# A change to a kernel

A Trainium2 kernel in Tile for eight cores. Each change is traced through the code before it is run; then its result is given, and at the end why.

## The inputs

From the reference program:

~~~python
D_MODEL = 1024
BATCH = 1
SEQ = 512
DEPTH = 2
N_EVEN = (DEPTH + 1) // 2
N_ODD = DEPTH // 2
NORM_EPS = 1e-6
D_FF = 4 * D_MODEL
LRU_WIDTH = D_MODEL // 2
LRU_BLOCKS = 8
LRU_BLOCK = LRU_WIDTH // LRU_BLOCKS
CONV_WIDTH = 4
LRU_C = 8.0
RWKV_WIDTH = D_MODEL // 2
RWKV_HEAD = 64
RWKV_HEADS = RWKV_WIDTH // RWKV_HEAD
DECAY_LORA = 64
AAA_LORA = 64
GATE_LORA = 128
RWKV_LN_EPS = 64e-5
RWKV_COLS = 3 * RWKV_WIDTH + DECAY_LORA + AAA_LORA + GATE_LORA
AB_IN = 2 * LRU_WIDTH + RWKV_COLS
RET_HEADS = 4
RET_QK = D_MODEL
RET_V = 2 * D_MODEL
RET_DK = RET_QK // RET_HEADS
RET_DV = RET_V // RET_HEADS
RET_CHUNK = 128
RET_EPS = 1e-6
ROPE_BASE = 10000.0
RET_IN = 2 * RET_QK + 2 * RET_V
kernel_name = "hybrid_rglru_rwkv7_retention_trunk"
~~~

The reference program's inputs, by name, type and shape, before any split over the cores:

~~~text
x: bfloat16 [1, 512, 1024]
norm_mix_pre: bfloat16 [2, 1024]
norm_mix_post: bfloat16 [2, 1024]
norm_ffn_pre: bfloat16 [2, 1024]
norm_ffn_post: bfloat16 [2, 1024]
ffn_w_in: bfloat16 [2, 1024, 4096]
ffn_w_out: bfloat16 [2, 4096, 1024]
ab_w_in: bfloat16 [1, 1024, 2816]
ab_w_out: bfloat16 [1, 1024, 1024]
lru_conv_w: bfloat16 [1, 4, 512]
lru_conv_b: bfloat16 [1, 512]
lru_wa: bfloat16 [1, 8, 64, 64]
lru_ba: bfloat16 [1, 512]
lru_wx: bfloat16 [1, 8, 64, 64]
lru_bx: bfloat16 [1, 512]
lru_lambda: bfloat16 [1, 512]
rwkv_mu: bfloat16 [1, 1792]
rwkv_w0: bfloat16 [1, 512]
rwkv_w2: bfloat16 [1, 64, 512]
rwkv_a0: bfloat16 [1, 512]
rwkv_a2: bfloat16 [1, 64, 512]
rwkv_g2: bfloat16 [1, 128, 512]
rwkv_k_k: bfloat16 [1, 512]
rwkv_k_a: bfloat16 [1, 512]
rwkv_r_k: bfloat16 [1, 512]
rwkv_ln_w: bfloat16 [1, 512]
rwkv_ln_b: bfloat16 [1, 512]
ret_w_in: bfloat16 [1, 1024, 6144]
ret_w_out: bfloat16 [1, 2048, 1024]
~~~

## The kernel

This version passes the check below. Parts that the changes do not touch are left out, as marked.

~~~python
import numpy as np
import concourse.bass as bass
from concourse import mybir
AF = mybir.ActivationFunctionType
OP = mybir.AluOpType
BF = mybir.dt.bfloat16
F32 = mybir.dt.float32
AX = mybir.AxisListType
RG = [list(range(8))]
ALL = ("core_a", "core_b", "hbm")
try:
    import ml_dtypes
    NPBF = ml_dtypes.bfloat16
except ImportError:
    import jax.numpy as _jnp
    NPBF = _jnp.bfloat16
def input_shard_spec():
    v = (None, ALL)
    return {
        "ffn_w_in": (None, None, ALL),
        "ffn_w_out": (None, ALL, None),
        "lru_conv_w": (None, None, ALL),
# ... lines 23 to 46 left out
    same = (s // 64) == (t // 64)
# ... lines 48 to 57 left out
    cst = np.concatenate([mu_strict, mu_incl, ml_strict, eye, -eye, blk, shup, shdn, cen], axis=1)
    rot = np.concatenate([cos, sin], axis=1)
    return cst.astype(NPBF), rot.astype(NPBF), dm.astype(NPBF)
def kernel(tc, ins, outs):
    nc = tc.nc
    out = outs[0]
    V, S, G, PE = nc.vector, nc.scalar, nc.gpsimd, nc.tensor
# ... lines 65 to 69 left out
    with tc.sbuf_pool(name="sb", bufs=1) as pool, tc.psum_pool(name="ps", bufs=8) as pp:
# ... lines 71 to 73 left out
        def T(shape, dt=F32, tag=None, bufs=1, main=False):
            cnt[0] += 1
            n = tag or ("t%d" % cnt[0])
            return (pool if main else cur[0]).tile(list(shape), dt, name="%s_%d" % (n, cnt[0]), tag=n, bufs=bufs)
        def P(shape=(128, 512), dt=F32):
            cnt[0] += 1
            return pp.tile(list(shape), dt, name="p%d" % cnt[0], tag="ps")
        pid = nc.sync.partition_id()
        pid_a = nc.scalar.partition_id()
        def table(name):
            tc.keep_in_program_order(nc.scalar.preload_act_table_set(name))
        LNEXP, TANH = "natural_log_exp_and_others", "exp_and_others"
# ... lines 86 to 89 left out
        cst = T([128, 1152], BF, main=True)
        MUS, MUI, MLS = cst[:, 0:128], cst[:, 128:256], cst[:, 256:384]
        EYE, NEYE, BLK = cst[:, 384:512], cst[:, 512:640], cst[:, 640:768]
        SHUP, SHDN = cst[:, 768:896], cst[:, 896:1024]
        CEN = cst[:, 1024:1152]
# ... lines 95 to 105 left out
        MR, MK, MV, MDW, MDA, MDG = 13, 14, 15, 16, 17, 18
# ... lines 107 to 117 left out
        def load_w(o, base):
            nc.sync.dma_start(out=abw[:, :, o:o + 64], in_=wsrc[:, :, bass.ds(pid * 64 + base, 64)])
# ... lines 120 to 137 left out
        xo = T([64, 1024], BF)
        nc.sync.dma_start(out=xo[:], in_=ins["x"][0, bass.ds(pid * 64, 64), :])
        abo = T([128, 8, 1024], BF, main=True)
        for hh in range(2):
# ... lines 142 to 149 left out
        def load_ffn(l):
            nc.sync.dma_start(out=fi[l][:], in_=ins["ffn_w_in"][l, :, :].rearrange("(k p) c -> p k c", p=128))
            nc.sync.dma_start(out=fo[l][:], in_=ins["ffn_w_out"][l, :, :].rearrange("(k p) c -> p k c", p=128))
# ... lines 153 to 172 left out
        order.__enter__()
        def warm(n, w=512):
            pw_ = P()
            for i in range(n):
                PE.matmul(pw_[:, 0:w], ones[:], wones[:, 0:w], start=True, stop=True)
# ... lines 178 to 183 left out
        EPS, LNEPS, C15, LQ, LH, TINY = [kc[:, j:j + 1] for j in range(6)]
# ... lines 185 to 196 left out
        junk2 = T([128, 1024], BF)
# ... lines 198 to 223 left out
        for hh in range(2):
# ... lines 225 to 228 left out
        def vc(i):
            return vec[:, i:i + 1]
# ... lines 231 to 246 left out
        def group(col):
            ps = P()
            for kt in range(8):
                for hh in range(2):
                    PE.matmul(ps[hh * 64:hh * 64 + 64, 0:259], abw[:, kt, col:col + 64],
                              xT[:, kt, hh * 256:hh * 256 + 259], start=(kt == 0), stop=(kt == 7))
            return ps
        def mix(ps, mi, dt=F32):
            t1 = T([128, 256], tag="mixt", bufs=3)
            act(t1[:], ps[:, 3:259], AF.Copy, scale=om[:, mi - MR:mi - MR + 1])
            o = T([128, 256], dt)
            V.scalar_tensor_tensor(o[:], ps[:, 2:258], vc(mi), t1[:], OP.mult, OP.add)
            return o
        def half_mm(wi, rhs):
            ps = P()
            for hh in range(2):
                hs = slice(hh * 64, hh * 64 + 64)
                PE.matmul(ps[hs, 0:256], w2[hs, wi, :], rhs[hs, :], start=True, stop=True)
            return ps
        def t2(ap):
            return ap.rearrange("p (j t) -> p j t", j=2)
# ... lines 268 to 270 left out
        for hh in range(2):
# ... lines 272 to 284 left out
        L = T([128, 256])
# ... lines 286 to 313 left out
        for hh in range(2):
# ... lines 315 to 317 left out
            t1 = T([128, 256], tag="mixt", bufs=3)
            act(t1[:], psd[:, 1:257], AF.Copy, scale=om[:, 5:6])
            dg = T([128, 256])
            V.scalar_tensor_tensor(dg[:], psd[:, 0:256], vc(MDG), t1[:], OP.mult, OP.add)
            dgs.append(dg)
            if hh == 0:
                act(eN[:], Lr[:], AF.Exp, scale=-1.0)
                pr = half_mm(2, cvb)
                pi = half_mm(3, cvb)
                Tr = T([128, 256])
                act(Tr[:], pr[:, 0:256], AF.Tanh, scale=0.5, bias=hv[:, BA:BA + 1])
                Ti = T([128, 256])
                act(Ti[:], pi[:, 0:256], AF.Tanh, scale=0.5, bias=hv[:, BX:BX + 1])
                act(dg[:], dg[:], AF.Tanh, scale=0.5)
        act(eX[:], Lx[:], AF.Exp)
        kx = mix(group(64), MK)
        act(eP[:], Lr[:], AF.Exp)
        kk2 = T([128, 256], BF)
        T2 = T([128, 256])
        agt = T([128, 256])
        act(dgs[1][:], dgs[1][:], AF.Tanh, scale=0.5)
        act(kk2[:], kx[:], AF.Square, scale=vc(KK))
        rx = mix(group(0), MR)
        act(T2[:], Tr[:], AF.Tanh, scale=cc[:, 0:1], bias=cc[:, 0:1])
        act(agt[:], ag2[:], AF.Tanh, scale=0.7978845608028654)
        pk = P()
# ... lines 344 to 346 left out
        for hh in range(2):
            G.tensor_scalar(sdg[:, hh * 256:(hh + 1) * 256], dgs[hh][:], 0.5, 0.5, OP.mult, OP.add)
        kkr = T([128, 256])
        V.tensor_scalar(kkr[:], kx[:], vc(KK), None, OP.mult)
# ... lines 351 to 356 left out
        kp = T([128, 256])
        V.tensor_scalar(kp[:], aa[:], vc(KA), oka[:], OP.mult, OP.add)
        V.tensor_tensor(kp[:], kp[:], kx[:], OP.mult)
        gel = T([128, 256])
        V.scalar_tensor_tensor(gel[:], agt[:], 1.0, agx[:], OP.add, OP.mult)
        iu = T([128, 256])
        V.scalar_tensor_tensor(iu[:], Ti[:], 1.0, cva[:], OP.add, OP.mult)
        act(kn[:], kn[:], AF.Ln, scale=float(2.0 ** 30))
        act(kn[:], kn[:], AF.Exp, scale=-0.5, bias=C15)
        kt_ = T([128, 256], BF)
        V.tensor_tensor(kt_[:], kp[:], eN[:], OP.mult)
        ZR = T([128, 2, 2, 128], BF)
        V.tensor_tensor(ZR[:, :, 1, :], t2(rx[:]), t2(eP[:]), OP.mult)
        bt = T([128, 256], BF)
        V.tensor_tensor(bt[:], bf_[:], kn[:], OP.mult)
        V.tensor_tensor(ZR[:, :, 0, :], t2(zf[:]), t2(kn[:]), OP.mult)
        rkb = T([128, 256], BF)
        V.scalar_tensor_tensor(rkb[:], rx[:], vc(RK), kp[:], OP.mult, OP.mult)
        la, lb = T([128, 256]), T([128, 256])
        act(la[:], T2[:], AF.Ln, scale=2.0, bias=TINY)
        act(lb[:], T2[:], AF.Ln, bias=1.0)
        G.tensor_tensor(la[:], la[:], lb[:], OP.subtract)
        aL = T([128, 256])
        act(aL[:], Tr[:], AF.Exp, scale=cc[:, 1:2], bias=cc[:, 1:2])
        psg = P((128, 2, 2, 64))
        for hh in range(2):
            for j in range(2):
                PE.matmul(psg[:, hh, j, :], sdg[:, hh * 256 + j * 128:hh * 256 + (j + 1) * 128], g2[:], start=True, stop=True)
        pt = P((128, 3, 2, 128), BF)
        psv = P((128, 2, 128))
        for j in range(2):
            PE.matmul(psv[:, j, :], vx[:, j * 128:(j + 1) * 128], CEN, start=True, stop=True)
        def tok_t(n, src):
            for j in range(2):
                PE.transpose(pt[:, n, j, :], src[:, j * 128:(j + 1) * 128], EYE)
        tok_t(0, vx)
        warm(12, 128)
        tok_t(2, kt_)
        warm(12, 128)
        tok = T([128, 4, 2, 2, 64], BF)
        act(tok[:, 3].rearrange("p b c d -> p b (c d)"), psv[:], AF.Copy)
        MZR = cst[:, 0:256].rearrange("p (a t) -> p a t", a=2).unsqueeze(1).to_broadcast([128, 2, 2, 128])
        MLB = MLS.unsqueeze(1).to_broadcast([128, 2, 128])
        BT = T([128, 2, 2, 2, 128], BF)
        KT = T([128, 2, 2, 2, 128], BF)
        A0_ = T([128, 2, 2, 128], BF)
        psB, psK, psA = [P((128, 2, 2, 128)) for _ in range(2)], [P((128, 2, 2, 128)) for _ in range(2)], [P((128, 2, 128)) for _ in range(2)]
        def pair_mm(dst, lhs, rhs):
            for j in range(2):
                for hh in range(2):
                    hs = slice(hh * 64, hh * 64 + 64)
                    js = slice(j * 128, j * 128 + 128)
                    PE.matmul(dst[hh][:, j], lhs(hs, js, j), rhs(hs, js, j), start=True, stop=True)
        pair_mm(psB, lambda hs, js, j: bt[hs, js], lambda hs, js, j: ZR[hs, j, :, :])
        pair_mm(psA, lambda hs, js, j: ZR[hs, j, 0, :], lambda hs, js, j: bt[hs, js])
        pair_mm(psK, lambda hs, js, j: kt_[hs, js], lambda hs, js, j: ZR[hs, j, :, :])
        tok_t(1, bt)
        act(tok[:, 0:3].rearrange("p a b c d -> p (a b c d)"), pt[:].rearrange("p a b c -> p (a b c)"), AF.Copy)
        MUB = MUS.unsqueeze(1).to_broadcast([128, 2, 128])
        MIB = MUI.unsqueeze(1).to_broadcast([128, 2, 128])
        for hh in range(2):
            V.tensor_tensor(BT[:, hh, :, 0, :], psB[hh][:, :, 0, :], MUB, OP.mult)
            V.tensor_tensor(A0_[:, hh], psA[hh][:], MLB, OP.mult)
        for hh in range(2):
            V.tensor_tensor(KT[:, hh], psK[hh][:], MZR, OP.mult)
        for hh in range(2):
            V.tensor_tensor(BT[:, hh, :, 1, :], psB[hh][:, :, 1, :], MIB, OP.mult)
        D = T([128, 4])
        dd = T([128, 4])
        V.tensor_tensor(dd[:, 1:4], Lm[:, 1:4], Lm[:, 0:3], OP.subtract)
        le = T([128, 2], F32)
        V.tensor_tensor(le[:, 0:1], L[:, 255:256], Lm[:, 3:4], OP.subtract)
        leh = T([128, 2], BF)
        V.tensor_copy(leh[:, 0:1], le[:, 0:1])
        V.tensor_tensor(le[:, 1:2], le[:, 0:1], leh[:, 0:1], OP.subtract)
        V.tensor_copy(leh[:, 1:2], le[:, 1:2])
        psX = [P((128, 2, 128)) for _ in range(2)]
        X = [T([128, 2, 128], BF, tag="X%d" % hh, bufs=2) for hh in range(2)]
        def evac_x(hh, dst):
            act(dst, psX[hh][:], AF.Copy)
        AT = [BT[:, hh, :, 0, :] for hh in range(2)]
        AN = [A0_[:, hh] for hh in range(2)]
        for p in range(6):
            nAT, nAN = [], []
            if p < 5:
                for hh in range(2):
                    pn = P((128, 2, 2, 128))
                    for j in range(2):
                        PE.matmul(pn[:, 0, j, :], AN[hh][:, j], AT[hh][:, j], start=True, stop=True)
                        PE.matmul(pn[:, 1, j, :], AT[hh][:, j], AN[hh][:, j], start=True, stop=True)
                    ap_ = T([128, 2, 2, 128], BF, tag="pow%d" % hh, bufs=2)
                    if hh == 0:
                        V.tensor_copy(ap_[:], pn[:])
                    else:
                        act(ap_[:], pn[:], AF.Copy)
                    nAT.append(ap_[:, 0])
                    nAN.append(ap_[:, 1])
            if p == 0:
                for hh in range(2):
                    hs = slice(hh * 64, hh * 64 + 64)
                    for j in range(2):
                        PE.matmul(psX[hh][:, j, 0:64], ZR[hs, j, 0, :], NEYE[hs, hh * 64:hh * 64 + 64], start=(j == 0), stop=True, skip_group_check=True)
                        PE.matmul(psX[hh][:, j, 64:128], KT[:, hh, j, 0, :], tok[:, 3, j, hh, :], start=False, stop=True, skip_group_check=True)
            for hh in range(2):
                evac_x(hh, X[hh][:])
            for hh in range(2):
                for j in range(2):
                    PE.matmul(psX[hh][:, j, :], AT[hh][:, j], X[hh][:, j], start=False, stop=True, skip_group_check=True)
            warm(2, 128)
            X = [T([128, 2, 128], BF, tag="X%d" % hh, bufs=2) for hh in range(2)]
            AT, AN = nAT, nAN
            if p == 0:
                psb = P((128, 2, 2))
                for j in range(2):
                    PE.matmul(psb[:, j, :], rkb[:, j * 128:(j + 1) * 128], BLK[:, 0:128:64], start=True, stop=True)
                pl = P()
                PE.matmul(pl[:, 0:1], SHUP, leh[:, 0:1], start=True, stop=False)
                PE.matmul(pl[:, 0:1], SHUP, leh[:, 1:2], start=False, stop=True)
                V.tensor_tensor(dd[:, 0:1], pl[:, 0:1], Lm[:, 0:1], OP.add)
                bon = T([128, 2, 2])
                V.tensor_copy(bon[:], psb[:])
                bv = T([128, 2, 2, 64])
                G.tensor_tensor(bv[:], tok[:, 0].rearrange("p j h c -> p h j c"),
                                bon[:].rearrange("p j h -> p h j").unsqueeze(3).to_broadcast([128, 2, 2, 64]), OP.mult)
                G.tensor_tensor(bv[:].rearrange("p h j c -> p (h j) c"), bv[:].rearrange("p h j c -> p (h j) c"),
                                lnwb[:, 1, :].unsqueeze(1).to_broadcast([128, 4, 64]), OP.add)
                gw = T([128, 2, 2, 64])
                V.tensor_tensor(gw[:].rearrange("p h j c -> p (h j) c"), psg[:].rearrange("p h j c -> p (h j) c"),
                                lnwb[:, 0, :].unsqueeze(1).to_broadcast([128, 4, 64]), OP.mult)
                act(la[:], la[:], AF.Exp, scale=0.5, bias=LQ)
                dr = T([128, 256])
                G.tensor_tensor(dr[:], la[:], iu[:], OP.mult)
            if p == 1:
                act(D[:], dd[:], AF.Exp)
                hl = T([128, 256])
                V.tensor_tensor_scan(hl[0:64, :], aL[0:64, :], dr[0:64, :], 0.0, OP.mult, OP.add)
                hb_ = T([128, 2], BF)
                hb32 = T([128, 1])
                V.memset(hb_[64:128, :], 0.0)
                V.tensor_copy(hb_[0:64, 0:1], hl[0:64, 255:256])
                V.tensor_tensor(hb32[0:64, :], hl[0:64, 255:256], hb_[0:64, 0:1], OP.subtract)
                V.tensor_copy(hb_[0:64, 1:2], hb32[0:64, :])
            if p == 2:
                gb = T([128, 2, 2, 64], BF)
                V.tensor_tensor(gb[:], psg[:], bv[:], OP.mult)
            if p == 3:
                pse = P()
                PE.matmul(pse[:, 0:1], SHUP, hb_[:, 0:1], start=True, stop=False)
                PE.matmul(pse[:, 0:1], SHUP, hb_[:, 1:2], start=False, stop=True)
                hi = T([128, 1])
                V.tensor_copy(hi[64:128, :], pse[64:128, 0:1])
                V.tensor_tensor_scan(hl[64:128, :], aL[64:128, :], dr[64:128, :], hi[64:128, 0:1], OP.mult, OP.add)
                yab = T([128, 256], BF)
                G.tensor_tensor(yab[:], hl[:], gel[:], OP.mult)
                p0f = pay0[:].rearrange("p s t -> p (s t)")
                G.tensor_copy(p0f[0:64, 0:256], yab[0:64, :])
        for hh in range(2):
            evac_x(hh, X[hh][:])
        pxo = P((128, 8, 64), BF)
        for kt in range(8):
            PE.transpose(pxo[:, kt, :], xo[:, kt * 128:(kt + 1) * 128], EYE[0:64, 0:64])
        V.tensor_copy(h[:], pxo[:])
        psh = P()
        PE.matmul(psh[:, 0:256], SHDN, yab[:], start=True, stop=True)
        V.tensor_copy(p0f[0:64, 256:512], psh[0:64, 0:256])
        psM = [P((128, 4, 64)) for _ in range(2)]
        psN = [P((128, 4, 64)) for _ in range(2)]
        fresh = set()
        for c in range(7):
            hh, j, ch = c // 4, (c // 2) % 2, c % 2
            ts_ = slice(ch * 64, ch * 64 + 64)
            d = c + 1
            dh = slice((d // 4) * 64, (d // 4) * 64 + 64)
            new = (ch, d // 4) not in fresh
            fresh.add((ch, d // 4))
            PE.matmul(psN[ch][dh, d % 4, :], tok[ts_, 1, j, hh, :], X[hh][ts_, j, 64:128], start=new, stop=False, skip_group_check=True)
            PE.matmul(psN[ch][dh, d % 4, :], tok[ts_, 2, j, hh, :], tok[ts_, 3, j, hh, :], start=False, stop=(c == 0), skip_group_check=True)
        for c in range(1, 7):
            hh, j, ch = c // 4, (c // 2) % 2, c % 2
            ts_ = slice(ch * 64, ch * 64 + 64)
            sh = slice(hh * 64, hh * 64 + 64)
            PE.matmul(psM[ch][sh, c % 4, :], X[hh][ts_, j, 0:64], tok[ts_, 1, j, hh, :], start=(c in (1, 2, 4, 5)), stop=False, skip_group_check=True)
            PE.matmul(psM[ch][sh, c % 4, :], EYE[ts_, ts_], EYE[ts_, ts_], start=False, stop=True, skip_group_check=True)
        MT = T([128, 4, 64], BF)
        act(MT[0:64, 1:4:2, :], psM[1][0:64, 1:4:2, :], AF.Copy)
        act(MT[0:64, 2, :], psM[0][0:64, 2, :], AF.Copy)
        act(MT[64:128, 0:3:2, :], psM[0][64:128, 0:3:2, :], AF.Copy)
        act(MT[64:128, 1, :], psM[1][64:128, 1, :], AF.Copy)
        St = T([128, 4, 64], BF)
        V.tensor_scalar(St[0:64, 1, :], psN[0][0:64, 1, :], D[0:64, 1:2], None, OP.mult)
        psE = P((128, 2, 128))
        for j in range(2):
            for hh in range(2):
                hs = slice(hh * 64, hh * 64 + 64)
                PE.matmul(psE[hs, j, :], X[hh][:, j, 0:64], BT[:, hh, j, 1, :], start=True, stop=True)
        ET = T([128, 2, 128], BF)
        V.tensor_tensor(ET[:], psE[:], ZR[:, :, 1, :], OP.add)
        psY = [P((128, 2, 64)) for _ in range(2)]
        for hh in range(2):
            for j in range(2):
                PE.matmul(psY[hh][:, j, :], BT[:, hh, j, 1, :], X[hh][:, j, 64:128], start=(j == 0), stop=False, skip_group_check=True)
                PE.matmul(psY[hh][:, j, :], KT[:, hh, j, 1, :], tok[:, 3, j, hh, :], start=False, stop=True, skip_group_check=True)
        def state_y(c):
            hh, j, ch = c // 4, (c // 2) % 2, c % 2
            hs = slice(hh * 64, hh * 64 + 64)
            PE.matmul(psY[hh][ch * 64:ch * 64 + 64, j, :], ET[hs, j, ch * 64:ch * 64 + 64], St[hs, c % 4, :], start=False, stop=True, skip_group_check=True)
        yv = T([128, 2, 2])
        ysq = T([128, 2, 2, 64])
        yt = T([128, 2, 2, 64], BF)
        pyt = [P((128, 256)) for _ in range(2)]
        def finish_a(hh):
            act(ysq[:, hh, 0, :], psY[hh][:, 0, :], AF.Square, accum_out=yv[:, hh, 0:1])
            act(ysq[:, hh, 1, :], psY[hh][:, 1, :], AF.Square, accum_out=yv[:, hh, 1:2])
            act(yv[:, hh, :], yv[:, hh, :], AF.Ln, scale=1.0 / 64, bias=LNEPS)
            act(yv[:, hh, :], yv[:, hh, :], AF.Exp, scale=-0.5)
            for j in range(2):
                V.scalar_tensor_tensor(yt[:, hh, j, :], psY[hh][:, j, :], yv[:, hh, j:j + 1], gw[:, hh, j, :], OP.mult, OP.mult)
        def finish_gb(hh):
            for j in range(2):
                PE.matmul(pyt[hh][64:128, j * 128:(j + 1) * 128], gb[:, hh, j, :], EYE, start=(j == 0), stop=False, skip_group_check=True)
        def finish_b(hh):
            for j in range(2):
                PE.matmul(pyt[hh][64:128, j * 128:(j + 1) * 128], yt[:, hh, j, :], EYE, start=False, stop=True, skip_group_check=True)
            V.tensor_copy(p0f[64:128, hh * 256:hh * 256 + 256], pyt[hh][64:128, :])
        finish_gb(0)
        finish_gb(1)
        for c in range(0, 7):
            d = c + 1
            ch = c % 2
            sh = slice((c // 4) * 64, (c // 4) * 64 + 64)
            dh = slice((d // 4) * 64, (d // 4) * 64 + 64)
            if c > 0:
                PE.matmul(psN[ch][dh, d % 4, :], MT[sh, c % 4, :], St[sh, c % 4, :], start=False, stop=True, skip_group_check=True)
                state_y(c)
                warm(3, 128)
                V.tensor_scalar(St[dh, d % 4, :], psN[ch][dh, d % 4, :], D[dh, d % 4:d % 4 + 1], None, OP.mult)
            if c == 3:
                finish_a(0)
        state_y(7)
        finish_a(1)
        finish_b(0)
        finish_b(1)
        order.__exit__(None, None, None)
        order = tc.manual_schedule(engines={mybir.EngineType.Activation, mybir.EngineType.PE, mybir.EngineType.DVE})
        order.__enter__()
        def a2a(dst, src):
            with tc.collective(replica_groups=RG, shared_outs=[dst], sems=1) as co:
                (recv,) = co.sems
                inc = co.remote_dma_broadcast_einops(dst, src, remote_sem=recv, rearrange="R P S F -> S P R F")
                co.wait_inc(recv, inc, acquire=[dst])
        def allgather(*pairs):
            dsts = [d for d, _ in pairs]
            with tc.collective(replica_groups=RG, shared_outs=dsts, sems=len(pairs)) as co:
                incs = [co.remote_dma_broadcast_einops(d, s, remote_sem=sem, repeat="R P F -> S P R F")
                        for (d, s), sem in zip(pairs, co.sems)]
                for d, sem, inc in zip(dsts, co.sems, incs):
                    co.wait_inc(sem, inc, acquire=[d])
        class Exchange:
            def __init__(self, dsts):
                self.dsts = dsts
                self.cm = tc.collective(replica_groups=RG, shared_outs=dsts, sems=len(dsts))
                self.co = self.cm.__enter__()
                self.sems = list(self.co.sems)
                self.inc = {}
            def a2a(self, i, src):
                self.inc[i] = self.co.remote_dma_broadcast_einops(self.dsts[i], src, remote_sem=self.sems[i], rearrange="R P S F -> S P R F")
            def ag(self, i, src):
                self.inc[i] = self.co.remote_dma_broadcast_einops(self.dsts[i], src, remote_sem=self.sems[i], repeat="R P F -> S P R F")
            def wait(self):
                for i, inc in self.inc.items():
                    self.co.wait_inc(self.sems[i], inc, acquire=[self.dsts[i]])
                self.cm.__exit__(None, None, None)
        def flat(ap):
            return ap.rearrange("p k t -> p (k t)")
        def bc(g, n):
            return g.unsqueeze(2).to_broadcast([128, g.shape[1], n])
        def rowb(r, k):
            return r.unsqueeze(1).to_broadcast([128, k, r.shape[1]])
        HV = [slice(0, 4), slice(4, 8)]
        HT = [slice(0, 32), slice(32, 64)]
        def hg_old(g):
            o = T([128, 8, 64], F32, tag="hgo", bufs=1)
            G.tensor_tensor(o[:], h[:], bc(g, 64), OP.mult)
            return o
        def rstd(ps, w, sl=None):
            r = T([128, w], F32, tag="r%d" % w, bufs=2)
            act(r[:], ps, AF.Ln, scale=1.0 / 1024, bias=EPS)
            act(r[:], r[:], AF.Exp, scale=-0.5)
            return r
        def post_send(pm, gpost, l, hgo):
            gg = T([128, 8], F32, tag="gg", bufs=2)
# ... lines 648 to 650 left out
            for q in range(2):
                sq = T([128, 4, 64], BF, tag="sq%d" % q, bufs=2)
                act(sq[:], pm[q][:], AF.Square)
                V.tensor_tensor(tg[:, HV[q], :], pm[q][:], bc(gg[:, HV[q]], 64), OP.mult)
                for k in range(4):
# ... lines 656 to 658 left out
            for q in range(2):
                V.tensor_tensor(tg[:, :, HT[q]], tg[:, :, HT[q]], rowb(r[:, HT[q]], 8), OP.mult)
                hg = T([128, 8, 32], BF, tag="hg%d" % q, bufs=2)
                V.tensor_tensor(hg[:], tg[:, :, HT[q]], hgo[:, :, HT[q]], OP.add)
                d = T([128, 8, 8, 32], BF, tag="hT%d" % q, bufs=2)
                hT.append(d)
                pairs.append((d[:].rearrange("p r k t -> p r (k t)"), flat(hg[:])))
            allgather(*pairs)
            for q in range(2):
# ... lines 668 to 672 left out
        class FFN:
            def __init__(self, l, hT):
                self.l, self.hT = l, hT
                self.hid = [T([128, 4, 256], BF, tag="hid%d" % q) for q in range(2)]
                self.pm = [None, None]
                self.rc = [[], []]
            def inp(self, q, mts):
                for mt in mts:
                    pb = P((128, 256))
                    for kt in range(8):
                        PE.matmul(pb[:].rearrange("p (r t) -> p r t", r=8), fi[self.l][:, kt, mt * 128:(mt + 1) * 128], self.hT[q][:, :, kt, :],
                                  start=(kt == 0), stop=(kt == 7))
                    rl = T([128, 256], BF, tag="rl", bufs=2)
                    act(rl[:], pb[:], AF.Relu)
                    V.tensor_tensor(self.hid[q][:, mt, :], rl[:], rl[:], OP.mult)
# ... lines 688 to 700 left out
            def out(self, q, pairs, sends=None):
                l, hid = self.l, self.hid[q]
                for pr_ in pairs:
                    if pr_ % 2 == 0:
                        self.pay = T([128, 8, 4, 32], BF, tag="pay%d%d" % (q, pr_ // 2))
                    po = P((128, 2, 256))
                    for kt in range(4):
                        for c in range(2):
                            ct = pr_ * 2 + c
                            PE.matmul(po[:, c, :], fo[l][:, kt, ct * 128:(ct + 1) * 128], hid[:, kt, :],
                                      start=(kt == 0 and c == 0), stop=(kt == 3), skip_group_check=True)
                    src = po[:].rearrange("p c (s t) -> p c s t", s=8)
                    dst = self.pay[:, :, (pr_ % 2) * 2:(pr_ % 2) * 2 + 2, :].rearrange("p s c t -> p c s t")
                    if pr_ % 2 == 0:
                        act(dst, src, AF.Copy)
                    else:
                        V.tensor_copy(dst, src)
                        src = self.pay[:].rearrange("p s c t -> p s (c t)")
                        if sends is None:
                            rc = T([128, 8, 4, 32], BF, tag="rcv%d%d" % (q, pr_ // 2))
                            a2a(rc[:].rearrange("p r c t -> p r (c t)"), src)
                            self.rc[q].append(rc)
                        else:
                            sends(pr_ // 2, src)
            def exchange(self, extra):
                self.rc[1] = [T([128, 8, 4, 32], BF, tag="rcv1%d" % i) for i in range(2)]
                return Exchange([rc[:].rearrange("p r c t -> p r (c t)") for rc in self.rc[1]] + [extra])
            def sum(self, q):
                pm = P((128, 8, 32))
                for i, rc in enumerate(self.rc[q]):
                    for rr in range(8):
                        PE.matmul(pm[:, HV[i], :], EYE, rc[:, rr, :, :], start=(i == 0 and rr == 0), stop=(rr == 7), skip_group_check=True)
                self.pm[q] = pm
            def sq1(self, q, gpost):
                self.s1 = T([128, 8, 32], BF, tag="s1", bufs=2)
                act(self.s1[:], self.pm[q][:], AF.Square)
                self.t = T([128, 8, 32], F32, tag="pt", bufs=2)
                V.tensor_tensor(self.t[:], self.pm[q][:], bc(gpost, 32), OP.mult)
            def mm1(self, q):
                ps = P((128, 32))
                for i in range(2):
                    PE.matmul(ps[:], ones[0:1, :], self.ex[:, i, HT[q]], start=(i == 0), stop=False)
                for k in range(8):
                    PE.matmul(ps[:], ones[:], self.s1[:, k, :], start=False, stop=(k == 7))
                r = T([128, 32], F32, tag="r32", bufs=2)
                act(r[:], ps[:], AF.Ln, scale=1.0 / 1024)
                act(r[:], r[:], AF.Exp, scale=-0.5)
                V.tensor_tensor(self.t[:], self.t[:], rowb(r[:], 8), OP.mult)
        def ret_sq(q):
            s2 = T([128, 8, 32], BF, tag="s1", bufs=2)
            act(s2[:], h[:, :, HT[q]], AF.Square)
            hg1 = T([128, 8, 32], F32, tag="pt", bufs=2)
            V.tensor_tensor(hg1[:], h[:, :, HT[q]], bc(gv[:, 0, 1, :], 32), OP.mult)
            return s2, hg1
        def ret_mm(q, s2, hg1):
            ps = P((128, 32))
            for k in range(8):
                PE.matmul(ps[:], ones[:], s2[:, k, :], start=(k == 0), stop=(k == 7))
            r1 = rstd(ps[:], 32)
            hn = T([128, 8, 32], BF, tag="hg%d" % q, bufs=2)
            V.tensor_tensor(hn[:], hg1[:], rowb(r1[:], 8), OP.mult)
            return hn
        def recv_h(q):
            return T([128, 8, 8, 32], BF, tag="hT%d" % q, bufs=2)
        def rkt(d):
            return d[:].rearrange("p r k t -> p r (k t)")
        m0_cm.__exit__(None, None, None)
        m1_cm = tc.sbuf_pool(name="m1", bufs=1, reuse_waits="tile")
        cur[0] = m1_cm.__enter__()
        rc0 = T([128, 8, 64], BF)
        a2a(rc0[:], pay0[:])
        hgo = hg_old(gv[:, 2, 0, :])
        warm(10, 128)
        pm0 = [P((128, 4, 64)) for _ in range(2)]
        for ct in range(8):
            for r in range(8):
                PE.matmul(pm0[ct // 4][:, ct % 4, :], abo[:, r, ct * 128:(ct + 1) * 128], rc0[:, r, :], start=(ct % 4 == 0 and r == 0), stop=(r == 7), skip_group_check=True)
        hT = post_send(pm0, gv[:, 1, 0, :], 0, hgo)
        warm(10)
        F = FFN(0, hT)
        F.inp(0, range(4))
# ... lines 782 to 787 left out
        F.mm1(0)
        V.tensor_tensor(h[:, :, HT[0]], h[:, :, HT[0]], F.t[:], OP.add)
        hT1 = [recv_h(0), None]
        X = F.exchange(rkt(hT1[0]))
# ... lines 792 to 801 left out
        def feat(w, q, pm=None, ts=(0, 1)):
            pm = pm or P((128, 2, 256))
            for t in ts:
                for kt in range(8):
                    PE.matmul(pm[:, t, :].rearrange("p (r t) -> p r t", r=8), rw[:, kt, w, t * 128:(t + 1) * 128], hT1[q][:, :, kt, :],
                              start=(kt == 0 and t == 0), stop=(kt == 7), skip_group_check=True)
            return pm
        def rotary(pm, q, o):
            cs = slice(q * 256, q * 256 + 256)
            s = T([128, 2, 256], BF, tag="rs", bufs=2)
            act(s[:], pm[:], AF.Copy)
            mc = T([128, 2, 256], BF, tag="rmc", bufs=1)
            ms = T([128, 2, 256], BF, tag="rms", bufs=1)
            V.tensor_tensor(mc[:], s[:], rowb(cosb[:, cs], 2), OP.mult)
            V.tensor_tensor(ms[:], s[:], rowb(sinb[:, cs], 2), OP.mult)
            V.tensor_tensor(o[:, 0, cs], mc[:, 0, :], ms[:, 1, :], OP.subtract)
            V.tensor_tensor(o[:, 1, cs], mc[:, 1, :], ms[:, 0, :], OP.add)
        def vfeat(q, pv_, g):
            for kt in range(8):
                for u in range(4):
                    PE.matmul(pv_[u * 32:u * 32 + 32, g, :], hT1[q][:, g * 4 + u, kt, :], rw[:, kt, 2, :], start=(kt == 0), stop=(kt == 7),
                              skip_group_check=True, tile_position=(0, u * 32))
        def gate(pm, q):
            cs = slice(q * 256, q * 256 + 256)
            tg = T([128, 2, 256], F32, tag="tg", bufs=2)
            act(tg[:], pm[:], AF.Tanh, scale=0.5)
            V.scalar_tensor_tensor(sg[:, :, cs], tg[:], 1.0, pm[:], OP.add, OP.mult)
        pq = feat(0, 0)
        rotary(pq, 0, q_)
# ... lines 831 to 833 left out
        F.mm1(1)
        V.tensor_tensor(h[:, :, HT[1]], h[:, :, HT[1]], F.t[:], OP.add)
        s2 = ret_sq(1)
        feat(1, 0, pk_, (1,))
# ... lines 838 to 860 left out
        def own(ap, g):
            return ap.rearrange("p (h o) -> p h o", h=2)[:, :, g * 128:(g + 1) * 128]
# ... lines 863 to 876 left out
        def grp(ap, g):
            return ap.rearrange("p (h r t) -> p r h t", h=2, r=8)[:, g * 4:g * 4 + 4]
# ... lines 879 to 916 left out
        F = FFN(1, hT)
# ... lines 918 to 926 left out
        def finish(q):
            hb = T([128, 8, 32], BF, tag="hb", bufs=2)
            V.tensor_tensor(hb[:], h[:, :, HT[q]], F.t[:], OP.add)
            return hb
        def rows_out(q, hb):
            pf = P((128, 256), BF)
            for k in range(8):
                ps_ = slice((k // 2) * 32, (k // 2) * 32 + 32)
                PE.transpose(pf[ps_, (k % 2) * 128:(k % 2) * 128 + 128], hb[:, k, :], EYE, tile_position=(0, (k // 2) * 32))
            of = T([128, 256], BF, tag="of%d" % q)
            act(of[:], pf[:], AF.Copy)
            return of
        og = [T([128, 8, 256], BF, tag="og%d" % q) for q in range(2)]
        def store(q):
            for k in range(4):
                nc.sync.dma_start(out=outv[q, k], in_=og[q][k * 32:k * 32 + 32, :, :])
        X = F.exchange(og[0][:])
# ... lines 944 to 952 left out
        of = rows_out(1, finish(1))
# ... lines 954 to 958 left out
~~~

## The check

Each version is built for the chip and then run in the instruction-level simulator with its race detector on. The run must end, and the outputs must be finite and agree with the reference within bounds. A version can fail by a data race, a semaphore race, a deadlock, NaN or inf, wrong values, a read of memory that it has not written, or a refusal by the build. The simulator fills memory that was never written with NaN and refuses most reads of bytes that still belong to an earlier tile. Tile gives a tile its slot at its first write; tiles of one tag take their slots in the order in which the code first writes them, while other ready work may be reordered; a deadlock over slots is found when the kernel is built. The race detector takes semaphore waits and drains, with what follows from them, as order. Queue order serves between TensorE's matmuls and transposes, except in the row-tile case below; on another engine it does not order a compute instruction's write after an earlier compute instruction's read, whatever the distance. It also counts as data races, when nothing orders them, two engines on one PSUM bank and 32-partition quadrant, reads included; two matmuls from different row tiles of one tiling mode into one bank and quadrant; and two Pool instructions in which different Q7 cores both read or both write the same 16 partitions, the cores being counted from each operand's start partition. A wait on an engine's compute instruction covers its earlier compute instructions. Most reads of SBUF or PSUM bytes last written under another tensor's name are refused, padding included.

## Change 1, to the kernel above

~~~diff
--- before.py
+++ after.py
@@ -382,6 +382,10 @@
         for hh in range(2):
             for j in range(2):
                 PE.matmul(psg[:, hh, j, :], sdg[:, hh * 256 + j * 128:hh * 256 + (j + 1) * 128], g2[:], start=True, stop=True)
+        pxo = P((128, 8, 64), BF)
+        for kt in range(8):
+            PE.transpose(pxo[:, kt, :], xo[:, kt * 128:(kt + 1) * 128], EYE[0:64, 0:64])
+        warm(14, 128)
         pt = P((128, 3, 2, 128), BF)
         psv = P((128, 2, 128))
         for j in range(2):
@@ -390,12 +394,12 @@
             for j in range(2):
                 PE.transpose(pt[:, n, j, :], src[:, j * 128:(j + 1) * 128], EYE)
         tok_t(0, vx)
-        warm(12, 128)
+        warm(18, 128)
         tok_t(2, kt_)
-        warm(12, 128)
+        warm(6, 128)
         tok = T([128, 4, 2, 2, 64], BF)
         act(tok[:, 3].rearrange("p b c d -> p b (c d)"), psv[:], AF.Copy)
-        MZR = cst[:, 0:256].rearrange("p (a t) -> p a t", a=2).unsqueeze(1).to_broadcast([128, 2, 2, 128])
+        act(h[:], pxo[:], AF.Copy)
         MLB = MLS.unsqueeze(1).to_broadcast([128, 2, 128])
         BT = T([128, 2, 2, 2, 128], BF)
         KT = T([128, 2, 2, 2, 128], BF)
@@ -411,16 +415,17 @@
         pair_mm(psA, lambda hs, js, j: ZR[hs, j, 0, :], lambda hs, js, j: bt[hs, js])
         pair_mm(psK, lambda hs, js, j: kt_[hs, js], lambda hs, js, j: ZR[hs, j, :, :])
         tok_t(1, bt)
-        act(tok[:, 0:3].rearrange("p a b c d -> p (a b c d)"), pt[:].rearrange("p a b c -> p (a b c)"), AF.Copy)
         MUB = MUS.unsqueeze(1).to_broadcast([128, 2, 128])
         MIB = MUI.unsqueeze(1).to_broadcast([128, 2, 128])
         for hh in range(2):
             V.tensor_tensor(BT[:, hh, :, 0, :], psB[hh][:, :, 0, :], MUB, OP.mult)
             V.tensor_tensor(A0_[:, hh], psA[hh][:], MLB, OP.mult)
         for hh in range(2):
-            V.tensor_tensor(KT[:, hh], psK[hh][:], MZR, OP.mult)
+            V.tensor_tensor(KT[:, hh, :, 0, :], psK[hh][:, :, 0, :], MUB, OP.mult)
+        raw = junk2[:].rearrange("p (a b c d) -> p a b c d", a=2, b=2, c=2)
         for hh in range(2):
-            V.tensor_tensor(BT[:, hh, :, 1, :], psB[hh][:, :, 1, :], MIB, OP.mult)
+            act(raw[:, 0, hh], psB[hh][:, :, 1, :], AF.Copy)
+        act(raw[:, 1, 0], psK[0][:, :, 1, :], AF.Copy)
         D = T([128, 4])
         dd = T([128, 4])
         V.tensor_tensor(dd[:, 1:4], Lm[:, 1:4], Lm[:, 0:3], OP.subtract)
@@ -432,40 +437,57 @@
         V.tensor_copy(leh[:, 1:2], le[:, 1:2])
         psX = [P((128, 2, 128)) for _ in range(2)]
         X = [T([128, 2, 128], BF, tag="X%d" % hh, bufs=2) for hh in range(2)]
-        def evac_x(hh, dst):
-            act(dst, psX[hh][:], AF.Copy)
-        AT = [BT[:, hh, :, 0, :] for hh in range(2)]
-        AN = [A0_[:, hh] for hh in range(2)]
-        for p in range(6):
-            nAT, nAN = [], []
-            if p < 5:
-                for hh in range(2):
-                    pn = P((128, 2, 2, 128))
-                    for j in range(2):
-                        PE.matmul(pn[:, 0, j, :], AN[hh][:, j], AT[hh][:, j], start=True, stop=True)
-                        PE.matmul(pn[:, 1, j, :], AT[hh][:, j], AN[hh][:, j], start=True, stop=True)
-                    ap_ = T([128, 2, 2, 128], BF, tag="pow%d" % hh, bufs=2)
-                    if hh == 0:
-                        V.tensor_copy(ap_[:], pn[:])
-                    else:
-                        act(ap_[:], pn[:], AF.Copy)
-                    nAT.append(ap_[:, 0])
-                    nAN.append(ap_[:, 1])
-            if p == 0:
-                for hh in range(2):
-                    hs = slice(hh * 64, hh * 64 + 64)
-                    for j in range(2):
-                        PE.matmul(psX[hh][:, j, 0:64], ZR[hs, j, 0, :], NEYE[hs, hh * 64:hh * 64 + 64], start=(j == 0), stop=True, skip_group_check=True)
-                        PE.matmul(psX[hh][:, j, 64:128], KT[:, hh, j, 0, :], tok[:, 3, j, hh, :], start=False, stop=True, skip_group_check=True)
-            for hh in range(2):
-                evac_x(hh, X[hh][:])
+        A = {(hh, j): (BT[:, hh, j, 0, :], A0_[:, hh, j]) for hh in range(2) for j in range(2)}
+        levels = [A]
+        def square(p, order_, engines):
+            nxt = {}
+            for hh, j in order_:
+                at, an = levels[p][hh, j]
+                pn = P((128, 2, 128))
+                n = 2 if p < 4 else 1
+                PE.matmul(pn[:, 0, :], an, at, start=True, stop=True)
+                if n == 2:
+                    PE.matmul(pn[:, 1, :], at, an, start=True, stop=True)
+                t = T([128, 2, 128], BF, tag="pow%d%d" % (hh, j), bufs=3)
+                if engines[hh, j]:
+                    act(t[:, 0:n], pn[:, 0:n], AF.Copy)
+                else:
+                    V.tensor_copy(t[:, 0:n], pn[:, 0:n])
+                nxt[hh, j] = (t[:, 0, :], t[:, 1, :])
+            levels.append(nxt)
+        def evac_x(hh, on_act=True):
+            t = T([128, 2, 128], BF, tag="X%d" % hh, bufs=2)
+            if on_act:
+                act(t[:], psX[hh][:], AF.Copy)
+            else:
+                V.tensor_copy(t[:], psX[hh][:])
+            X[hh] = t
+        def apply(p):
             for hh in range(2):
                 for j in range(2):
-                    PE.matmul(psX[hh][:, j, :], AT[hh][:, j], X[hh][:, j], start=False, stop=True, skip_group_check=True)
-            warm(2, 128)
-            X = [T([128, 2, 128], BF, tag="X%d" % hh, bufs=2) for hh in range(2)]
-            AT, AN = nAT, nAN
-            if p == 0:
+                    PE.matmul(psX[hh][:, j, :], levels[p][hh, j][0], X[hh][:, j], start=False, stop=True, skip_group_check=True)
+        X = [None, None]
+        HJ = [(0, 0), (0, 1), (1, 0), (1, 1)]
+        HJ2 = [(0, 1), (0, 0), (1, 1), (1, 0)]
+        square(0, HJ, {k: k[0] == 0 for k in HJ})
+        act(raw[:, 1, 1], psK[1][:, :, 1, :], AF.Copy)
+        for hh in range(2):
+            hs = slice(hh * 64, hh * 64 + 64)
+            for j in range(2):
+                PE.matmul(psX[hh][:, j, 0:64], ZR[hs, j, 0, :], NEYE[hs, hh * 64:hh * 64 + 64], start=(j == 0), stop=True, skip_group_check=True)
+                PE.matmul(psX[hh][:, j, 64:128], KT[:, hh, j, 0, :], tok[:, 3, j, hh, :], start=False, stop=True, skip_group_check=True)
+        for p in range(1, 5):
+            square(p, HJ2, {k: k[1] == 0 for k in HJ})
+            for hh in range(2):
+                evac_x(hh)
+            if p == 1:
+                act(tok[:, 0:3].rearrange("p a b c d -> p (a b c d)"), pt[:].rearrange("p a b c -> p (a b c)"), AF.Copy)
+                G.tensor_tensor(BT[:, 0, :, 1, :], raw[:, 0, 0], MIB, OP.mult)
+                G.tensor_tensor(BT[:, 1, :, 1, :], raw[:, 0, 1], MIB, OP.mult)
+                G.tensor_tensor(KT[:, 0, :, 1, :], raw[:, 1, 0], MIB, OP.mult)
+                G.tensor_tensor(KT[:, 1, :, 1, :], raw[:, 1, 1], MIB, OP.mult)
+            apply(p - 1)
+            if p == 1:
                 psb = P((128, 2, 2))
                 for j in range(2):
                     PE.matmul(psb[:, j, :], rkb[:, j * 128:(j + 1) * 128], BLK[:, 0:128:64], start=True, stop=True)
@@ -486,7 +508,7 @@
                 act(la[:], la[:], AF.Exp, scale=0.5, bias=LQ)
                 dr = T([128, 256])
                 G.tensor_tensor(dr[:], la[:], iu[:], OP.mult)
-            if p == 1:
+            if p == 2:
                 act(D[:], dd[:], AF.Exp)
                 hl = T([128, 256])
                 V.tensor_tensor_scan(hl[0:64, :], aL[0:64, :], dr[0:64, :], 0.0, OP.mult, OP.add)
@@ -496,10 +518,10 @@
                 V.tensor_copy(hb_[0:64, 0:1], hl[0:64, 255:256])
                 V.tensor_tensor(hb32[0:64, :], hl[0:64, 255:256], hb_[0:64, 0:1], OP.subtract)
                 V.tensor_copy(hb_[0:64, 1:2], hb32[0:64, :])
-            if p == 2:
+            if p == 3:
                 gb = T([128, 2, 2, 64], BF)
                 V.tensor_tensor(gb[:], psg[:], bv[:], OP.mult)
-            if p == 3:
+            if p == 4:
                 pse = P()
                 PE.matmul(pse[:, 0:1], SHUP, hb_[:, 0:1], start=True, stop=False)
                 PE.matmul(pse[:, 0:1], SHUP, hb_[:, 1:2], start=False, stop=True)
@@ -510,92 +532,128 @@
                 G.tensor_tensor(yab[:], hl[:], gel[:], OP.mult)
                 p0f = pay0[:].rearrange("p s t -> p (s t)")
                 G.tensor_copy(p0f[0:64, 0:256], yab[0:64, :])
-        for hh in range(2):
-            evac_x(hh, X[hh][:])
-        pxo = P((128, 8, 64), BF)
-        for kt in range(8):
-            PE.transpose(pxo[:, kt, :], xo[:, kt * 128:(kt + 1) * 128], EYE[0:64, 0:64])
-        V.tensor_copy(h[:], pxo[:])
-        psh = P()
-        PE.matmul(psh[:, 0:256], SHDN, yab[:], start=True, stop=True)
-        V.tensor_copy(p0f[0:64, 256:512], psh[0:64, 0:256])
+        for p in (4, 5):
+            evac_x(0)
+            evac_x(1, False)
+            apply(p)
+        evac_x(0)
+        evac_x(1, False)
         psM = [P((128, 4, 64)) for _ in range(2)]
         psN = [P((128, 4, 64)) for _ in range(2)]
+        MT = T([128, 4, 64], BF)
+        St = T([128, 4, 64], BF)
         fresh = set()
-        for c in range(7):
-            hh, j, ch = c // 4, (c // 2) % 2, c % 2
-            ts_ = slice(ch * 64, ch * 64 + 64)
+        def chunk(c):
+            ch = c % 2
+            return c // 4, (c // 2) % 2, ch, slice(ch * 64, ch * 64 + 64), slice((c // 4) * 64, (c // 4) * 64 + 64)
+        def map_n(c):
+            hh, j, ch, ts_, sh = chunk(c)
             d = c + 1
-            dh = slice((d // 4) * 64, (d // 4) * 64 + 64)
+            dh = chunk(d)[4] if d < 8 else None
             new = (ch, d // 4) not in fresh
             fresh.add((ch, d // 4))
             PE.matmul(psN[ch][dh, d % 4, :], tok[ts_, 1, j, hh, :], X[hh][ts_, j, 64:128], start=new, stop=False, skip_group_check=True)
             PE.matmul(psN[ch][dh, d % 4, :], tok[ts_, 2, j, hh, :], tok[ts_, 3, j, hh, :], start=False, stop=(c == 0), skip_group_check=True)
-        for c in range(1, 7):
-            hh, j, ch = c // 4, (c // 2) % 2, c % 2
-            ts_ = slice(ch * 64, ch * 64 + 64)
-            sh = slice(hh * 64, hh * 64 + 64)
+        def map_m(c):
+            hh, j, ch, ts_, sh = chunk(c)
             PE.matmul(psM[ch][sh, c % 4, :], X[hh][ts_, j, 0:64], tok[ts_, 1, j, hh, :], start=(c in (1, 2, 4, 5)), stop=False, skip_group_check=True)
             PE.matmul(psM[ch][sh, c % 4, :], EYE[ts_, ts_], EYE[ts_, ts_], start=False, stop=True, skip_group_check=True)
-        MT = T([128, 4, 64], BF)
-        act(MT[0:64, 1:4:2, :], psM[1][0:64, 1:4:2, :], AF.Copy)
-        act(MT[0:64, 2, :], psM[0][0:64, 2, :], AF.Copy)
-        act(MT[64:128, 0:3:2, :], psM[0][64:128, 0:3:2, :], AF.Copy)
-        act(MT[64:128, 1, :], psM[1][64:128, 1, :], AF.Copy)
-        St = T([128, 4, 64], BF)
-        V.tensor_scalar(St[0:64, 1, :], psN[0][0:64, 1, :], D[0:64, 1:2], None, OP.mult)
+        def step(c):
+            hh, j, ch, ts_, sh = chunk(c)
+            dh, d = chunk(c + 1)[4], c + 1
+            if c > 0:
+                PE.matmul(psN[ch][dh, d % 4, :], MT[sh, c % 4, :], St[sh, c % 4, :], start=False, stop=True, skip_group_check=True)
+            act(St[dh, d % 4, :], psN[ch][dh, d % 4, :], AF.Copy, scale=D[dh, d % 4:d % 4 + 1])
         psE = P((128, 2, 128))
-        for j in range(2):
-            for hh in range(2):
-                hs = slice(hh * 64, hh * 64 + 64)
-                PE.matmul(psE[hs, j, :], X[hh][:, j, 0:64], BT[:, hh, j, 1, :], start=True, stop=True)
         ET = T([128, 2, 128], BF)
-        V.tensor_tensor(ET[:], psE[:], ZR[:, :, 1, :], OP.add)
         psY = [P((128, 2, 64)) for _ in range(2)]
-        for hh in range(2):
+        def e_mm():
+            for j in range(2):
+                for hh in range(2):
+                    hs = slice(hh * 64, hh * 64 + 64)
+                    PE.matmul(psE[hs, j, :], X[hh][:, j, 0:64], BT[:, hh, j, 1, :], start=True, stop=True)
+            V.tensor_tensor(ET[:], psE[:], ZR[:, :, 1, :], OP.add)
+        def y_mm(hh):
             for j in range(2):
                 PE.matmul(psY[hh][:, j, :], BT[:, hh, j, 1, :], X[hh][:, j, 64:128], start=(j == 0), stop=False, skip_group_check=True)
                 PE.matmul(psY[hh][:, j, :], KT[:, hh, j, 1, :], tok[:, 3, j, hh, :], start=False, stop=True, skip_group_check=True)
         def state_y(c):
-            hh, j, ch = c // 4, (c // 2) % 2, c % 2
-            hs = slice(hh * 64, hh * 64 + 64)
-            PE.matmul(psY[hh][ch * 64:ch * 64 + 64, j, :], ET[hs, j, ch * 64:ch * 64 + 64], St[hs, c % 4, :], start=False, stop=True, skip_group_check=True)
+            hh, j, ch, ts_, hs = chunk(c)
+            PE.matmul(psY[hh][ts_, j, :], ET[hs, j, ts_], St[hs, c % 4, :], start=False, stop=True, skip_group_check=True)
         yv = T([128, 2, 2])
         ysq = T([128, 2, 2, 64])
         yt = T([128, 2, 2, 64], BF)
-        pyt = [P((128, 256)) for _ in range(2)]
-        def finish_a(hh):
-            act(ysq[:, hh, 0, :], psY[hh][:, 0, :], AF.Square, accum_out=yv[:, hh, 0:1])
-            act(ysq[:, hh, 1, :], psY[hh][:, 1, :], AF.Square, accum_out=yv[:, hh, 1:2])
-            act(yv[:, hh, :], yv[:, hh, :], AF.Ln, scale=1.0 / 64, bias=LNEPS)
-            act(yv[:, hh, :], yv[:, hh, :], AF.Exp, scale=-0.5)
-            for j in range(2):
+        def fin_sq(hh, j, on_act=False):
+            if on_act:
+                act(ysq[:, hh, j, :], psY[hh][:, j, :], AF.Square, accum_out=yv[:, hh, j:j + 1])
+            else:
+                yc = T([128, 64], tag="yc", bufs=2)
+                V.tensor_copy(yc[:], psY[hh][:, j, :])
+                V.scalar_tensor_tensor(ysq[:, hh, j, :], psY[hh][:, j, :], 1.0, yc[:], OP.mult, OP.mult, accum_out=yv[:, hh, j:j + 1])
+        def fin_n(hh, j0, j1):
+            act(yv[:, hh, j0:j1], yv[:, hh, j0:j1], AF.Ln, scale=1.0 / 64, bias=LNEPS)
+            act(yv[:, hh, j0:j1], yv[:, hh, j0:j1], AF.Exp, scale=-0.5)
+            for j in range(j0, j1):
                 V.scalar_tensor_tensor(yt[:, hh, j, :], psY[hh][:, j, :], yv[:, hh, j:j + 1], gw[:, hh, j, :], OP.mult, OP.mult)
-        def finish_gb(hh):
+        def fin_t(hh, j):
+            js = slice(j * 128, (j + 1) * 128)
+            PE.matmul(pyt[hh][64:128, js], yt[:, hh, j, :], EYE, start=False, stop=True, skip_group_check=True)
+            V.tensor_copy(p0f[64:128, hh * 256 + j * 128:hh * 256 + j * 128 + 128], pyt[hh][64:128, js])
+        def gb_mm(hh):
             for j in range(2):
                 PE.matmul(pyt[hh][64:128, j * 128:(j + 1) * 128], gb[:, hh, j, :], EYE, start=(j == 0), stop=False, skip_group_check=True)
-        def finish_b(hh):
-            for j in range(2):
-                PE.matmul(pyt[hh][64:128, j * 128:(j + 1) * 128], yt[:, hh, j, :], EYE, start=False, stop=True, skip_group_check=True)
-            V.tensor_copy(p0f[64:128, hh * 256:hh * 256 + 256], pyt[hh][64:128, :])
-        finish_gb(0)
-        finish_gb(1)
-        for c in range(0, 7):
-            d = c + 1
-            ch = c % 2
-            sh = slice((c // 4) * 64, (c // 4) * 64 + 64)
-            dh = slice((d // 4) * 64, (d // 4) * 64 + 64)
-            if c > 0:
-                PE.matmul(psN[ch][dh, d % 4, :], MT[sh, c % 4, :], St[sh, c % 4, :], start=False, stop=True, skip_group_check=True)
-                state_y(c)
-                warm(3, 128)
-                V.tensor_scalar(St[dh, d % 4, :], psN[ch][dh, d % 4, :], D[dh, d % 4:d % 4 + 1], None, OP.mult)
-            if c == 3:
-                finish_a(0)
+        map_n(0)
+        step(0)
+        map_m(1)
+        map_m(3)
+        act(MT[0:64, 1:4:2, :], psM[1][0:64, 1:4:2, :], AF.Copy)
+        map_n(1)
+        map_m(2)
+        V.tensor_copy(MT[0:64, 2, :], psM[0][0:64, 2, :])
+        step(1)
+        e_mm()
+        map_n(2)
+        y_mm(0)
+        step(2)
+        state_y(1)
+        for c in (4, 6, 5):
+            map_m(c)
+        V.tensor_copy(MT[64:128, 0:3:2, :], psM[0][64:128, 0:3:2, :])
+        V.tensor_copy(MT[64:128, 1, :], psM[1][64:128, 1, :])
+        map_n(3)
+        step(3)
+        state_y(2)
+        fin_sq(0, 0)
+        for c in (4, 5, 6):
+            map_n(c)
+        y_mm(1)
+        psh = P()
+        PE.matmul(psh[:, 0:256], SHDN, yab[:], start=True, stop=True)
+        step(4)
+        state_y(3)
+        fin_sq(0, 1)
+        act(p0f[0:64, 256:512], psh[0:64, 0:256], AF.Copy)
+        pyt = [P((128, 256)) for _ in range(2)]
+        gb_mm(0)
+        warm(3, 128)
+        step(5)
+        state_y(4)
+        gb_mm(1)
+        fin_n(0, 0, 2)
+        warm(2, 128)
+        step(6)
+        state_y(5)
+        fin_sq(1, 0)
+        for j in range(2):
+            fin_t(0, j)
+        warm(3, 128)
+        state_y(6)
         state_y(7)
-        finish_a(1)
-        finish_b(0)
-        finish_b(1)
+        fin_sq(1, 1, True)
+        fin_n(1, 0, 2)
+        warm(14, 128)
+        fin_t(1, 0)
+        fin_t(1, 1)
         order.__exit__(None, None, None)
         order = tc.manual_schedule(engines={mybir.EngineType.Activation, mybir.EngineType.PE, mybir.EngineType.DVE})
         order.__enter__()
@@ -770,7 +828,7 @@
         rc0 = T([128, 8, 64], BF)
         a2a(rc0[:], pay0[:])
         hgo = hg_old(gv[:, 2, 0, :])
-        warm(10, 128)
+        warm(24, 128)
         pm0 = [P((128, 4, 64)) for _ in range(2)]
         for ct in range(8):
             for r in range(8):
~~~

### Trace

1. The diff, in order.
- `pxo` transposes plus `warm(14,128)` move ahead of `pt`/`psv`; the warm counts change.
- `MZR` goes; `act(h[:], pxo[:])` replaces the later Vector copy.
- The `tok[:,0:3]` evacuation moves to p == 1. The masked `BT`/`KT` slot-1 halves go through `raw` (a view of `junk2`) and then Pool.
- Powers become `square`/`apply`, tags `pow%d%d`, bufs=3; `evac_x` allocates its own X tile.
- The p-blocks shift by one; `for p in (4, 5)` follows.
- `psM`/`psN`/`psE`/`psY` work becomes `map_n`, `map_m`, `step`, `state_y`, `fin_*`, interleaved.
- `warm(24,128)` after the first exchange.

2. PSUM slots, 8 of tag "ps", early part. `psg` and `pt` stay live; `pxo` and `psv` are freed by two Scalar copies issued before `pair_mm`. Then psB, psA and psK take 6: 2 + 6 = 8. The Vector products free psA and the raw copies free psB and psK[0], so `square(0)` has up to 5 slots. psK[1] is freed by `act(raw[:, 1, 1], ...)`, which sits before psX's first write in the code and needs only psK. In p = 1 the holders are psg, pt, psX×2, leaving 4 for rotating `pn`; each `pn` is emptied by a copy depending only on its matmuls. No cycle appears.

3. PSUM slots, late part. psN×2, psY×2, psh, pyt×2 and one warm tile make 8, with psE and psM already read out by ET and the MT copies. `pw_` has no reader. This fits.

4. Does a power tile get overwritten while still needed? `square(p)` writes level p+1. `square(3)` writes the fourth tile of a tag, replacing level 1; `apply(1)` ran in p = 2. `square(4)` replaces level 2, last used by `apply(2)` in p = 3. `apply(4)` and `apply(5)` read levels 4 and 5, both resident. With `n = 1` at p = 4, `t[:,1]` is unwritten, but level 5 is read only through `[0]`. Closed.

5. Round count: evac/apply for 0..3 in the loop, 4 and 5 after, then a last evac. That is six applies, equal to the old loop. The X tiles created before `X = [None, None]` are never written and take no slot.

6. `raw`: 2·2·2·128 = 1024 columns of `junk2`; `raw[:,0,hh]` and `raw[:,1,hh]` are each [128,2,128], all four written by Scalar before Pool reads them. Pool operands are SBUF only, starting at partition 0 on both sides, so each core stays on its own partitions. `e_mm`/`y_mm` read the results later under tile tracking.

7. `fin_sq` on Vector takes psY (PSUM) and `yc` (SBUF): one PSUM tensor, legal. Its accumulator is taken as a sum; the Trainium skill does not say which reduction this builder picks. `fin_sq(0,0)` follows `state_y(1)`, `fin_sq(0,1)` follows `state_y(3)`, `fin_sq(1,0)` follows `state_y(5)`, `fin_sq(1,1)` follows `state_y(7)`. All chunks of each j are in.

8. Accumulation flags in psN. `map_n(0)` starts (ch 0, half 0), `map_n(1)` starts (1,0), `map_n(3)` (1,1), `map_n(4)` (0,1). `map_n(2)` uses start=False on a column whose bits were cleared, so it overwrites. No later start clears a live group, as the four starts lie in distinct bank × half pairs. Values are right if the writes are ordered.

9. Row tiles in psN. Operand partitions choose the row tile: `tok[ts_, ...]` in `map_n(c)` gives rows ch·64, and `MT[sh, ...]` in `step(c)` gives rows (c//4)·64. Both have K = 64 and M = 64, one tiling mode.
- c = 1: `map_n(1)` uses rows 64–127 into `psN[1][0:64, 2]`; `step(1)` uses rows 0–63 into the same address.
- c = 2: both use rows 0–63.
- c = 3: `map_n(3)` rows 64–127, `step(3)` rows 0–63, both into `psN[1][64:128, 0]`.
- c = 4: `map_n(4)` rows 0–63, `step(4)` rows 64–127, both into `psN[0][64:128, 1]`.
The Trainium skill's PSUM page says different row tiles cannot access one bank at once and that software must order them; queue order does not suffice here.

10. Was this ordered before? All old `map_n` matmuls preceded all `map_m`, and the first chain matmul read `MT[0:64, 1, :]`, copied by Scalar from psM[1]. That copy waited on map_m matmuls queued after every map_n, and a wait covers an engine's earlier instructions. So the removed layout carried the order implicitly.

11. Is there a wait at c = 1 now? PE order: map_n(0), map_m(1), map_m(3), map_n(1), map_m(2), step(1). `step(1)` reads `MT[0:64, 1, :]`, written by `act(MT[0:64, 1:4:2, :], psM[1]...)`, which waits on map_m(1)/map_m(3), both before `map_n(1)`. It reads `St[0:64, 1, :]`, written by `step(0)`'s Scalar copy, which waits on map_n(0). The copy `V.tensor_copy(MT[0:64, 2, :], ...)` does wait on map_m(2), but writes column 2, which step(1) does not read. psN[1] has no reader between `map_n(1)` and `step(1)`. map_m(2)'s slot for psM[0] waits only on readers of earlier tiles, which precede map_n(1). Nothing covers `map_n(1)`.

12. c = 3: `step(3)` waits on step(2)'s Scalar copy, whose matmul precedes `map_n(3)`; MT column 3 was done earlier. Unordered as well. c = 4: `St[64:128, 0]` comes from step(3)'s copy, whose matmul precedes `map_n(4)`; the MT[64:128] copies wait on map_m(4,6,5), earlier still. Unordered. c = 6: step(5) waits on step(4)'s copy, hence past map_n(6); ordered.

13. Would the builder insert the wait? Dependency tracking gives two TensorE instructions on one tensor only queue order, so no semaphore is to be expected for the pair. The remaining doubt is whether MT is tracked as a whole tile, which would order c = 1; c = 3 and c = 4 would stay open even then, since every MT copy depends on matmuls ahead of map_n(3).

14. Weighing: slots, tags, flags and values close. Three psN pairs cross row tiles in one bank and the same quadrants with no wait between them, on every schedule, since PE order is fixed. The forecast is a data race, first at `map_n(1)` against `step(1)`.

Verdict before the run: it fails with a data race (chance of passing: 12 in 100).

### Result

The version failed with a data race.

~~~text
concourse.bass_interp.WorkerRaceCondition: Worker process crashed during simulation: 1 (exit code 1), 2 (exit code 1), 3 (exit code 1), 4 (exit code 1), 5 (exit code 1), 6 (exit code 1), 7 (exit code 1), 8 (exit code 1)
Worker 1 raised bass_rust.PsumBankConflict: PSUM bank conflict (core 0): PE WRITE(p215_975) and the earlier PE WRITE(p215_975) both use PSUM bank 0, partitions 0-31, and nothing orders them: the earlier instruction is PE instruction #826 and engine PE is only synchronized with PE instructions through #822. PSUM collision: two Tensor Engine matmuls from different row tiles (stationary operands at SBUF partitions 64 and 0, tiling mode 64x64) write the same PSUM bank quadrant (partitions 0-63 and 0-63) without ordering. The PE array runs different row tiles of one tiling mode concurrently; on trn [cut]
Prior Instruction I-994 :  PE Matmult out=[dt.float32@p215_975_set+128:[[256, 64], [1, 64]]] in=[dt.bfloat16@t127_127_725_set+66304:[[1024, 64], [1, 64]], dt.bfloat16@t127_127_725_set+66048:[[1024, 64], [1, 64]]] start_tensor_calc=False stop_tensor_calc=False tile_size=(64, 64) tile_position=(64, 0) ldweights=False  layer=timed_kernel
Current Instruction I-998 :  PE Matmult out=[dt.float32@p215_975_set+128:[[256, 64], [1, 64]]] in=[dt.bfloat16@t217_217_977_set+64:[[256, 64], [1, 64]], dt.bfloat16@t216_216_976_set+64:[[256, 64], [1, 64]]] start_tensor_calc=False stop_tensor_calc=True tile_size=(64, 64) tile_position=(0, 0) ldweights=False  update:S[PE_88]++1 layer=timed_kernel
Prior Instruction Traceback:
File "kernel.py", line 610, in kernel
map_n(1)
File "kernel.py", line 556, in map_n
PE.matmul(psN[ch][dh, d % 4, :], tok[ts_, 2, j, hh, :], tok[ts_, 3, j, hh, :], start=False, stop=(c == 0), skip_group_check=True)
~~~

## Trying a fix

Step 11 found it: #826 is the second matmul of `map_n(1)`, rows 64; `step(1)`, rows 0, rewrites p215_975, synchronized only through #822. Steps 12 and 13 name the pairs at c = 3 and 4. Each `map_n` must precede a matmul whose result the chain awaits.

~~~diff
--- before.py
+++ after.py
@@ -605,13 +605,14 @@
         map_n(0)
         step(0)
+        map_n(1)
         map_m(1)
         map_m(3)
         act(MT[0:64, 1:4:2, :], psM[1][0:64, 1:4:2, :], AF.Copy)
-        map_n(1)
         map_m(2)
         V.tensor_copy(MT[0:64, 2, :], psM[0][0:64, 2, :])
         step(1)
         e_mm()
-        map_n(2)
+        for c in (2, 3, 4, 5, 6):
+            map_n(c)
         y_mm(0)
         step(2)
@@ -621,10 +622,7 @@
         V.tensor_copy(MT[64:128, 0:3:2, :], psM[0][64:128, 0:3:2, :])
         V.tensor_copy(MT[64:128, 1, :], psM[1][64:128, 1, :])
-        map_n(3)
         step(3)
         state_y(2)
         fin_sq(0, 0)
-        for c in (4, 5, 6):
-            map_n(c)
         y_mm(1)
         psh = P()
~~~

The Scalar copy of `MT` columns 1 and 3 now waits past `map_n(1)`, and `step(2)`'s copy waits past `map_n(2)` to `map_n(6)`, so `step(1)`, `step(3)` and `step(4)` are ordered. The `fresh` starts keep their bank halves, and no PSUM tile is added. Code behind the first stop has not run: the accumulator form in `fin_sq` remains open. A pass is more likely than not. Chance of passing: 71 in 100.

The patched version passed the check.

The check passed, so the pair at c = 1 is ordered and nothing it hid failed; it was not run on a chip. The patch cures the fault. No run tested the hunks alone. "Each `map_n` must precede a matmul whose result the chain awaits" is too wide: `map_n(5)` was already ordered after `step(3)`, and `map_n(2)` shares its row tile with `step(2)`. Four more maps, `map_n(3)` to `map_n(6)`, now stand ahead of `step(2)`, giving up part of the interleaving.

## Why change 1 failed

The deciding rule, from the check and the Trainium skill's PSUM page: different row tiles of one tiling mode may not write one bank and quadrant unless something more than queue order separates them. Before the change every matmul of what is now `map_n` came before those of what is now `map_m`, so the Scalar copy into `MT` that the chain waits for covered them all.

On a chip the hazard is real: the PSUM page gives error 1004 from 4 fp32 columns, and these write 64. Whether the two overlap in time there is not run.

The trace in hindsight. The verdict before the run was right, and its cause too: steps 9 and 11 decided it, naming the reported pair and finding no wait over `map_n(1)`.

One count is false. Step 14: "Three psN pairs cross row tiles"; there are four unordered ones. Missed is `map_n(6)` (rows 0–63) against `step(4)` (rows 64–127) in `psN[0][64:128]`. `step(3)` (rows 0–63) before `map_n(5)` (rows 64–127) in `psN[1][64:128]` crosses row tiles too, but is ordered: `step(3)`'s Scalar copy reads that bank between them, and Tile makes the later TensorE write wait for another engine's read of the same bank of a tile. The three beyond the reported one follow from the code, but no run reported them; the patched version orders all four.

Step 13's doubt is settled: had `step(1)` waited on `V.tensor_copy(MT[0:64, 2, :], ...)`, the pair would have been ordered. Step 13's expectation of queue order only is confirmed. The accumulator reading in step 7 rested on a guess; the patched version passed with those lines unchanged.

To carry over. When matmuls that write one PSUM bank are moved among others, list for each bank and quadrant every pair from different row tiles of one tiling mode, all columns included, and find the semaphore wait that covers the earlier one.
